# A change to a kernel

A Trainium2 kernel in Tile. Each change is traced through the code before it is run; then its result is given, and at the end why.

## The inputs

From the reference program:

~~~python
D_MODEL = 1024
BATCH = 1
SEQ = 512
DEPTH = 1
CHUNK = 64
GMLP_BLOCK = 128
GMLP_WIDTH = D_MODEL
GMLP_GROUPS = 8
GMLP_GROUP_DIM = GMLP_WIDTH // GMLP_GROUPS
MLSTM_HEADS = 4
MLSTM_HEAD_DIM = 256
MLSTM_WIDTH = MLSTM_HEADS * MLSTM_HEAD_DIM
CONV_K = 4
FFN_DIM = 4 * D_MODEL
EPS = 1e-6
OFF_U = 0
OFF_V = OFF_U + GMLP_WIDTH
OFF_Q = OFF_V + GMLP_WIDTH
OFF_K = OFF_Q + MLSTM_WIDTH
OFF_MV = OFF_K + MLSTM_WIDTH
OFF_O = OFF_MV + MLSTM_WIDTH
OFF_I = OFF_O + MLSTM_WIDTH
OFF_F = OFF_I + MLSTM_HEADS
OFF_GA = OFF_F + MLSTM_HEADS
OFF_GB = OFF_GA + D_MODEL
IN_COLS = OFF_GB + D_MODEL
_first_inputs = first_inputs
_narrow_inputs = first_inputs
DEPTH_2 = 2
HEAD_DIM = 64
A_HEADS = 4
DILATED_PATTERNS = ((128, 1), (512, 4), (2048, 16))
WIN_BLOCK = 64
B_HEADS = 8
MLA_Q_LORA = 384
MLA_KV_LORA = 256
MLA_NOPE = 64
MLA_ROPE = 32
MLA_V = 64
ROPE_THETA = 10000.0
C_HEADS = 4
DIFF_QK = 32
DIFF_V = 64
D_FF = 2816
QUERY_BLOCK = 128
NEG_INF = -1e30
def setup_inputs(seed=0):
    out = dict(first_inputs(seed))
    for name, value in second_inputs(seed + 1).items():
        if name != "x":
            out[name + "_2"] = value
    return out
def setup_inputs(seed=0):
    import zlib
    import numpy as np
    out = dict(_drawn_inputs(seed))
    spreads = {}
    factors = {'conv_b': 6.487,
     'ffn1_norm_2': 8.0,
     'mix_norm_2': 8.0,
     'mla_q_norm_2': 8.0,
     'mla_w_uq_2': 5.788,
     'mla_kv_norm_2': 8.0,
     'diff_lambda_q1_2': 8.0,
     'diff_lambda_k1_2': 8.0,
     'diff_lambda_q2_2': 8.0,
     'diff_lambda_k2_2': 8.0,
     'diff_head_norm_2': 41.789,
     'ffn2_norm_2': 8.0,
     'final_norm_2': 8.061}
    for name, (base, spread) in spreads.items():
        noise = np.random.default_rng([zlib.crc32(name.encode()), seed]).standard_normal(out[name].shape)
        drawn = base * np.exp(spread * noise) if base else spread * noise
        out[name] = __import__('jax').numpy.asarray(drawn.astype(out[name].dtype))
    for name, factor in factors.items():
        out[name] = (out[name] * factor).astype(out[name].dtype)
    return out
~~~

## The kernel

This version passes the check below. Parts that the changes do not touch are left out, as marked.

~~~python
# ... lines 1 to 3 stand in the diff
import concourse.bass as bass
import concourse.tile as tile
from concourse import mybir
from concourse._compat import with_exitstack
F32 = mybir.dt.float32
F32R = mybir.dt.float32r
I32 = mybir.dt.int32
AF = mybir.ActivationFunctionType
ALU = mybir.AluOpType
AX = mybir.AxisListType
PSUM = bass.MemoryType.PSUM
P = 128
T = 512
NT = 4
D = 1024
KT = 8
# ... lines 20 to 22 left out
CYCLE = 1 / 2400.0
FF1 = 4096
FF2 = 2816
NF2 = FF2 // P
# ... lines 27 to 36 left out
NPAR = _n
# ... lines 38 to 61 left out
MIX_ORDER = [6, 7, 0, 1, 2, 3, 4, 5]
# ... lines 63 to 70 left out
GATE = (3.0, 3.0, 1.5, 2.0, 1.5)
NORM = (3.6, 0.4, 1.6, 1.5, 1.2)
INV = (2.5, 1.5)
CHAIN = (4.0, 4.0, 3.3, 4.5)
END = (2.0, 1.0)
EARLY = 4
XLP = (0, 1, 2, 3, 4)
POOL1 = ("q",)
POOL2 = (True, True, False, 3)
# ... lines 80 to 87 stand in the diff
SLOPES = [2.0 ** (-(i + 1)) for i in range(8)]
class Chain:
    def __init__(self, net, gen):
        self.net, self.gen, self.at, self.done = net, gen, net.t, False
        net.chains.append(self)
        self.run()
    def run(self):
        while not self.done and self.at <= self.net.t:
            self.step()
    def step(self):
        try:
            self.at = self.net.t + next(self.gen)
        except StopIteration:
            self.done = True
            self.net.chains.remove(self)
    def finish(self):
        while not self.done:
            self.step()
def drain(gen):
    while True:
        try:
            next(gen)
        except StopIteration as e:
            return e.value
class Net:
    def __init__(self, ctx, tc, a):
        self.tc, self.nc, self.a = tc, tc.nc, a
        nc = self.nc
        pool = lambda name, bufs, **k: ctx.enter_context(tc.tile_pool(name=name, bufs=bufs, **k))
        self.cp = pool("const", 1)
        self.wp = pool("weights", 3)
        self.big = pool("big", SLOTS)
        self.tp = pool("tmp", 7)
        self.sp = pool("small", 4)
# ... lines 122 to 128 stand in the diff
        self.x = self.cp.tile([P, KT, T], F32, name="x")
        nc.sync.dma_start(out=par, in_=a["par"])
        self.ones = self.cp.tile([P, 2], F32, name="ones")
        nc.gpsimd.memset(self.ones, 1.0)
        self.ft = [self.cp.tile([40, P], F32R, name=f"ft{i}") for i in range(2)]
        for t in self.ft:
            nc.gpsimd.memset(t.bitcast(F32), 0.0)
        self.row = self.cp.tile([1, P], F32, name="row")
        nc.gpsimd.memset(self.row, 1.0)
        self.mhalf = self.cp.tile([P, 8], F32, name="mhalf")
        nc.gpsimd.memset(self.mhalf, -0.5)
    def par(self, name, i=0, n=1):
        s = PAR[name][0] + i
        return self.parp[:, s:s + n]
# ... lines 143 to 145 left out
    def slot(self, name, dt=F32R):
        return self.big.tile([P, SLOT], dt, name=name, tag="slot")
    def tmp(self, name, dt=F32, n=T):
        t = self.tp.tile([P, T], dt, name=name, tag="tmp")
        return t if n == T else t[:, :n]
    def tiny(self, name, n=8, tag=None, bufs=None):
        return self.sp.tile([P, n], F32, name=name, tag=tag or f"tiny{n}", **({"bufs": bufs} if bufs else {}))
    def spend(self, us):
        self.t += us
        for c in list(self.chains):
            c.run()
    def in_order(self, phase):
        return self.tc.manual_schedule(engines={getattr(mybir.EngineType, e) for e in ORDERED[phase]}) if ORDERED[phase] else ExitStack()
    def bank(self, tag, name):
        tag = self.small if tag == "small" else tag
        return self.ps.tile([P, T], F32, name=name, tag=tag, bufs=self.psb[tag])
    def split(self, hi, lo, src, pool=False):
        self.nc.scalar.activation(hi, src, AF.Copy)
        (self.nc.gpsimd if pool else self.nc.vector).tensor_tensor(lo, src, hi.bitcast(F32), op=ALU.subtract)
    def split_scaled(self, hi, lo, src, col):
# ... lines 166 to 184 stand in the diff
    def g_gemm(self, out, w, act, k0=0, start=True, stop=True, cols=slice(None)):
        wh, wl = w
        nk = wh.shape[1]
        for k in range(nk):
            xh, xl = act[k0 + k]
            self.mm3(out, wh[:, k, cols], wl[:, k, cols], xh, xl, start and k == 0, stop and k == nk - 1)
            self.spend(3 * T * CYCLE)
            yield
    def gemm_fm(self, *args, **k):
        drain(self.g_gemm(*args, **k))
    def act_slots(self, name, nk):
        out = []
        for i in range(nk):
            s = self.slot(f"{name}{i}")[:, :1024].rearrange("p (s t) -> p s t", s=2)
            out.append((s[:, 0], s[:, 1]))
        return out
# ... lines 201 to 209 left out
        nc.vector.scalar_tensor_tensor(t, src, scale, rb, op0=ALU.mult, op1=ALU.mult)
        nc.scalar.activation(hi, t, AF.Identity, bias=shift)
        nc.vector.scalar_tensor_tensor(lo, t, shift, hi.bitcast(F32), op0=ALU.add, op1=ALU.subtract)
    def g_rsqrt(self, ss, scale, n, tag=None, eps=EPS):
# ... lines 214 to 216 left out
        nc.vector.tensor_scalar(ms, ss, scale, eps, op0=ALU.mult, op1=ALU.add)
# ... lines 218 to 224 left out
    def tok_sum(self, acc, rows=P, what=None, n=1):
        ps = self.bank("small", "toksum")
        what = self.ones[:, 0:1] if what is None else what
# ... lines 228 to 247 left out
            out = self.sp.tile([P, T], F32, name=name, tag="rb", bufs=3)
        nc.scalar.activation(out, pb, AF.Copy)
        return out
    def g_bcast4(self, r, name, **k):
        f8 = self.tiny("f8")
        for h in range(2):
            self.nc.vector.tensor_copy(f8[:, 4 * h:4 * h + 4], r)
        yield NORM[4]
        return (yield from self.g_bcast(f8, name, **k))
    def sq_acc(self, acc, src, first, scale=None):
        nc = self.nc
        if first:
            nc.scalar.activation(acc, src, AF.Square, **({"scale": scale} if scale is not None else {}))
            return
        t = self.tmp("sq")
        nc.scalar.activation(t, src, AF.Square, **({"scale": scale} if scale is not None else {}))
        nc.vector.tensor_tensor(acc, acc, t, op=ALU.add)
    def acc(self, name):
        return self.sp.tile([P, T], F32, name=name, tag="acc", bufs=2)
    def start(self):
# ... lines 268 to 275 left out
        raw = self.tmp("sel")[:40]
        nc.sync.dma_start(out=raw, in_=a["sel"])
        self.raw = self.cp.tile([P, 48], F32, name="modraw")
        self.mod = self.cp.tile([P, 48], F32, name="mod")
        acc = self.acc("acc0")
# ... lines 281 to 291 left out
        xs = self.act_slots("xn", KT)
        outs = [self.bank("g", "slab0"), self.bank("g", "slab1"), self.bank("g", "slab2"), self.bank("s", "slab3"), self.bank("s", "slab4")]
        slab = lambda k: self.load_weights(a["w1s"][k], 5 * P)
        aw, ww, sc1 = {}, {}, {}
        def load(k):
            if k < KT:
                aw[k] = [self.ada_load(t) for t in (8 + k, k)]
# ... lines 299 to 311 left out
        ps, first = self.tok_sum(acc), modulation(0)
# ... lines 313 to 315 left out
        drain(first)
        bc = self.g_bcast4(drain(rs), "rb0", keep=True)
        next(bc)
        next(bc)
        rb = drain(bc)
        for k in range(KT):
            (xh, xl), shift, t = xs[k], self.mod[:, k:k + 1], self.tmp("xr")
            wh, wl = self.split_weights(ww[k], 5, P, pool=True)
# ... lines 324 to 328 left out
            if k + 1 < KT:
                drain(modulation(k + 1))
# ... lines 331 to 341 left out
        self.xs = xs
# ... lines 343 to 364 left out
    def g_gates(self, ps):
        nc = self.nc
        raw = self.slot("c1raw", F32)
# ... lines 368 to 383 left out
        nc.scalar.activation(u, e, AF.Exp, scale=-1.0)
# ... lines 385 to 398 left out
        A = row()
        nc.vector.tensor_tensor_scan(A, mask, cc, 0.0, op0=ALU.add, op1=ALU.max)
        m = u
        nc.vector.tensor_tensor(m, b, A, op=ALU.add)
# ... lines 403 to 446 left out
        outs = [banks[j // 2][:, (j % 2) * 256:(j % 2) * 256 + 256] for j in range(NT)]
# ... lines 448 to 457 left out
    def g_mlstm(self, h, qk, v, gates):
# ... lines 459 to 534 left out
        for k in range(2):
# ... lines 536 to 540 left out
            kk = 2 * h + k
            nc.vector.scalar_tensor_tensor(self.yb[kk], pt, self.par("hng", kk), self.yb[kk], op0=ALU.mult, op1=ALU.mult)
    def ogate(self, kk, o=None, gb=None):
# ... lines 544 to 548 left out
    def mv(self, h):
        nc = self.nc
        outs = self.tm_proj(self.a["w1t"][h], "g", "mv", self.xs)
# ... lines 552 to 557 left out
    def block1_in(self):
# ... lines 559 to 566 left out
        heads, order = [], ExitStack()
# ... lines 568 to 577 left out
        ws, bsb = (self.slot(n, F32)[:, :1024].rearrange("p (g n) -> p g n", g=8) for n in ("ws", "bsb"))
# ... lines 579 to 584 left out
        for n in range(4):
            outs = self.tm_proj(a["w1t"][4 + n], "g", "gv", self.xs)
# ... lines 587 to 591 left out
        norm = Chain(self, self.g_layernorm(v, lng, lnb))
# ... lines 593 to 608 left out
        order = ExitStack()
# ... lines 610 to 622 left out
    def g_layernorm(self, v, gain, shift):
        nc = self.nc
        st = self.tiny("gst", 8).rearrange("p (j n) -> p j n", j=NT)
        for j in range(NT):
            bs = self.sp.tile([P, 2, 6], F32, name="gbst", tag="gbst", bufs=2)
# ... lines 628 to 640 left out
    def block1_rest(self, mg):
        nc, a, x = self.nc, self.a, self.x
        mod = self.mod
        acc = self.acc("acc1")
        s2 = self.tiny("s2", 8)
# ... lines 646 to 655 left out
        norm = self.norm(acc)
        xs = self.act_slots("xm", KT)
# ... lines 658 to 664 left out
        acc = [self.acc("acc2"), self.acc("acc3")]
        fgn = self.tiny("fgn", 8, tag="fgn", bufs=1)
        nc.vector.tensor_tensor(fgn, self.par("final1", 0, 8), self.par("ffn1n0", 0, 8), op=ALU.mult)
        for half in range(2):
            hid = self.act_slots("hid", 16)
# ... lines 670 to 700 left out
            if half:
                nx = self.act_slots("x2", KT)
            for n in range(KT):
                o = self.bank("g", "ff2")
                for i in range(2):
                    self.gemm_fm(o, self.weights(a["w1b"][half, n, i], KT, P), hid, 8 * i, i == 0, i == 1)
                nc.vector.scalar_tensor_tensor(x[:, n], o, mod[:, 40 + n:41 + n], x[:, n], op0=ALU.mult, op1=ALU.add)
                if half:
                    self.split_scaled(nx[n][0], nx[n][1], x[:, n], fgn[:, n:n + 1])
                    self.sq_acc(acc[0], x[:, n], n == 0)
                    self.sq_acc(acc[1], x[:, n], n == 0, scale=self.par("final1", n))
        def gen():
            yield 2.5
            p0, p1 = self.tok_sum(acc[0]), self.tok_sum(acc[1])
            yield 0.6
            r = yield from self.g_rsqrt(p0, 1.0 / D, NT)
            r2 = self.tiny("r2", 4)
            nc.vector.tensor_tensor(r2, p1, r, op=ALU.mult)
            nc.vector.tensor_tensor(r2, r2, r, op=ALU.mult)
            rr = yield from self.g_rsqrt(r2, 1.0 / D, NT)
# ... lines 721 to 734 stand in the diff
        if scale is None:
            nc.vector.tensor_tensor(x[:, n], o, x[:, n], op=ALU.add)
        else:
            nc.vector.scalar_tensor_tensor(x[:, n], o, scale, x[:, n], op0=ALU.mult, op1=ALU.add)
        if nx is not None:
            self.split_scaled(nx[n][0], nx[n][1], x[:, n], self.par(gain, n))
        self.sq_acc(acc, x[:, n], n == 0)
    def norm(self, acc, keep=None):
        def gen():
            yield NORM[0]
            ps = self.tok_sum(acc)
            self.t += 0.6
            yield NORM[1]
            box.r = yield from self.g_rsqrt(ps, 1.0 / D, NT, tag=keep)
            box.rb = yield from self.g_bcast4(box.r, "rb")
# ... lines 750 to 809 stand in the diff
        ps = self.bank("small", "toksum")
        tiles = (2 * half, 2 * half + 1)
        for j in tiles:
            nc.tensor.matmul(ps[:, j:j + 1], acc[:, j * P:(j + 1) * P], self.ones[:, :1], start=True, stop=True)
        self.t += 0.3
        yield 0.3
        r = yield from self.g_rsqrt(ps[:, tiles[0]:tiles[1] + 1], 1.0 / D, 2)
        for h in range(2):
            nc.vector.tensor_copy(f8[:, 4 * h + tiles[0]:4 * h + tiles[1] + 1], r)
        yield END[1]
        pb = yield from self.g_bcast(f8, "rb", keep=True, tiles=tiles)
        rb = self.tmp("rb")[:, :256]
        nc.scalar.activation(rb, pb[:, cols], AF.Copy)
        for engine, first, n in ((nc.vector, 0, 3), (nc.gpsimd, 5, 3), (nc.vector, 3, 2)):
            tiles = slice(first, first + n)
            for t in range(first, first + n):
                y = self.x[:, t, cols]
                engine.tensor_tensor(y, y, pb[:, cols] if engine is nc.vector else rb, op=ALU.mult)
# ... lines 828 to 839 left out
        after = nc.vector.tensor_copy(self.posr, pi)
# ... lines 841 to 864 left out
        nc.vector.tensor_reduce(s, t, axis=AX.X, op=ALU.add)
# ... lines 866 to 872 left out
    def mix(self, l, xs, norm, gain):
# ... lines 874 to 882 left out
        def feature(key, done):
            def run(w):
                o = self.bank("g", key)
                yield from self.g_gemm(o, w, xs)
                yield from done(o)
            return lambda: self.weights(a["w2f"][l, FM2_AT[key]], KT, P, pool=True), run
        def scaled(key, factor=1.0):
            def done(o):
                t = self.tmp("qf")
                nc.vector.scalar_tensor_tensor(t, o, factor, get(norm, "rb"), op0=ALU.mult, op1=ALU.mult)
# ... lines 893 to 901 left out
        def stacked(key, factor, query):
            def done(o):
                t = self.tmp("qf")
                nc.vector.scalar_tensor_tensor(t, o, factor, get(norm, "rb"), op0=ALU.mult, op1=ALU.mult)
# ... lines 906 to 920 left out
        def values(name, src):
            def run(us):
                banks = [self.bank("g", name + "a"), self.bank("g", name + "b")]
                outs = [banks[j // 2][:, (j % 2) * 256:(j % 2) * 256 + 256] for j in range(NT)]
                for j in range(NT):
                    for k in range(KT):
                        wh, wl = us[k // 4]
                        xh, xl = xs[k]
                        s = slice(j * P, (j + 1) * P)
                        self.mm3(outs[j], xh[:, s], xl[:, s], wh[:, k % 4], wl[:, k % 4], k == 0, k == KT - 1)
                        self.spend(3 * 256 * CYCLE)
                        if k % 2:
                            yield
                r = get(norm, "r")
                v = self.wide(name, NT)
                for j in range(NT):
                    split_values(v[j], outs[j], r[:, j:j + 1], 4)
                    yield
                S[name] = v
            return lambda: [self.weights(src[i], 4, 256, True) for i in range(2)], run
        def latent(name, i, n, gn, last):
            def done(o):
# ... lines 943 to 954 left out
        def latent_norm(name, dim):
            yield CHAIN[0]
            box = S[name, "norm"]
# ... lines 958 to 979 left out
        def rotated_key():
            def done(o):
                t = self.tmp("kpt")
                nc.vector.tensor_tensor(t, o, get(norm, "rb"), op=ALU.mult)
                nc.vector.tensor_tensor(t, t, self.rot, op=ALU.mult)
                S["kk"] = [self.act_slots(f"kk{i}", 2) for i in range(2)]
                S["rotation"] = Chain(self, rotation(t))
                yield
            def rotation(t):
                yield CHAIN[3]
                pk = self.bank("g", "krot")
                nc.tensor.matmul(pk, self.c("mrot"), t, start=True, stop=True)
                self.t += 4 * T * CYCLE
                yield 0.2
                for i in range(2):
                    for hh in range(2):
                        rope = slice(64 - 64 * hh, 128 - 64 * hh)
                        hi, lo = S["kk"][i][hh]
# ... lines 998 to 1004 stand in the diff
                nc.gpsimd.tensor_tensor(w[:, :, 64:], raw, w[:, :, :64].bitcast(F32), op=ALU.subtract)
                return w
            def run(w):
                o = self.bank("g", "kpe")
                for k in range(KT):
                    for i in range(2):
                        nc.tensor.matmul(o, w[:, k], xs[k][i], start=k + i == 0, stop=k + i == KT)
                    self.spend(2 * T * CYCLE)
                    yield
                yield from done(o)
            return load, run
        def latent_values():
            def run(w):
                vb = [self.slot(f"vb{j}")[:, :1024] for j in range(NT)]
                ckv = S["ckv"]
                for j in range(NT):
                    o = self.bank("g", "vb")
                    for k in range(2):
                        s = slice(j * P, (j + 1) * P)
                        self.mm3(o, ckv[k][0][:, s], ckv[k][1][:, s], w[0][:, k], w[1][:, k], k == 0, k == 1)
                        self.spend(3 * T * CYCLE)
                        yield
                    split_values(vb[j], o, get(S["ckv", "norm"], "s")[:, j:j + 1], 8)
                S["vb"] = vb
            return lambda: self.weights(a["w2kv"][l], 2, T, pool=True), run
        def latent_qk(pr):
            def run(w):
                wh, wl = w
                wk = [t[:, 0, :256].rearrange("p (k n) -> p k n", k=2) for t in w]
                wq = [t[:, 0, 256:].rearrange("p (k n) -> p k n", k=3) for t in w]
                while pr > 1 and scored[0] < 2 * pr - 2:
                    yield "wait"
                S["rotation"].finish()
                kk = S["kk"][pr % 2]
                ok = self.bank("g", "kb")
                yield from self.g_gemm(ok, wk, S["ckv"])
                kf = self.tmp("kbf")
                nc.vector.tensor_tensor(kf, ok, get(S["ckv", "norm"], "b"), op=ALU.mult)
                for hh in range(2):
                    yield
                    nope = slice(64 * hh, 64 * hh + 64)
                    self.split(kk[hh][0][nope], kk[hh][1][nope], kf[nope], POOL2[0])
                qq = self.act_slots("qq", 2)
                for hh in range(2):
                    oq = self.bank("g", "qb")
                    yield from self.g_gemm(oq, wq, S["cq"], cols=slice(hh * P, (hh + 1) * P))
                    qf = self.tmp("qbf")
                    nc.vector.tensor_tensor(qf, oq, get(S["cq", "norm"], "b")[hh], op=ALU.mult)
                    yield
                    self.split(qq[hh][0], qq[hh][1], qf, POOL2[1])
                S["qq", pr] = qq
                yield
# ... lines 1057 to 1067 left out
        nx = []
        acc = self.acc("acc")
        def output():
            load = lambda n: self.weights(a["w2o"][l, n], KT, P, pool=n < POOL2[3])
            banks, ws = [], [load(0)]
            for n in range(3):
                banks.append(self.bank("g", "wo2"))
                for k in range(KT - 1):
                    while not ready[MIX_ORDER[k]]:
                        yield "wait"
                    wh, wl = ws[n]
                    xh, xl = mixed[MIX_ORDER[k]]
# ... lines 1080 to 1088 left out
            for n in range(3):
                wh, wl = ws[n]
                xh, xl = mixed[MIX_ORDER[k]]
# ... lines 1092 to 1098 left out
        def filler():
            w = jobs[0][0]()
            for i, (_, run) in enumerate(jobs):
                ahead = jobs[i + 1][0]() if i + 1 < len(jobs) else None
# ... lines 1103 to 1107 left out
        def pieces(us):
            owed[0] = min(owed[0] + us, 5.0)
            while owed[0] > 0:
                start = self.t
                if next(fill, "wait") == "wait":
# ... lines 1113 to 1129 left out
        def rest(st, j, p, values, h):
# ... lines 1131 to 1139 left out
            pt, t4 = st["pt"], tr.rearrange("p (b q) -> p b q", b=NT)
# ... lines 1141 to 1222 left out
        def keep(st, i, hh):
            if hh == 0:
                S["pair"] = self.sp.tile([P, T], F32, name="pair", tag="od", bufs=1)
            add_parts(S["pair"], st["out"], hh)
            if hh:
                S["scale", i].finish()
                (nc.gpsimd if i in POOLK else nc.vector).tensor_tensor(S["pair"], S["pair"], S["inverse", i], op=ALU.mult)
                mixed[i] = self.act_slots("mix", 1)[0]
                self.split(*mixed[i], S["pair"], i in POOLK)
                ready[i] = True
# ... lines 1233 to 1282 left out
        for _ in fill:
            pass
        self.small = "t"
        return nx, self.norm(acc)
    def run(self):
        nc, a = self.nc, self.a
        mg = self.block1_in()
        with self.in_order("rest"):
            xs, norm = self.block1_rest(mg)
        for l in range(2):
            xs, norm = self.ffn(xs, norm, 2 * l, f"mixn{l}")
            with self.in_order("mix"):
                xs, norm = self.mix(l, xs, norm, f"ffn2n{l}")
            if l == 0:
                xs, norm = self.ffn(xs, norm, 1, "ffn1n1")
        self.ffn(xs, norm, 3, None)
@with_exitstack
def body(ctx: ExitStack, tc: tile.TileContext, aps):
    Net(ctx, tc, aps).run()
# ... lines 1302 to 1307 stand in the diff
    w = w[:, n * 256:(n + 1) * 256].reshape(2, 4, P, 256)
    return w.transpose(0, 2, 1, 3).reshape(2, P, 1024)
def consts():
    cst = np.zeros((P, NCST), np.float32)
    def put(name, v):
        v = np.asarray(v, np.float32)
        s = CST[name][0]
        cst[:v.shape[0], s:s + v.shape[1]] = v
# ... lines 1316 to 1319 left out
    mult = (d <= 64).astype(int) + ((d % 4 == 0) & (d <= 256)) + (d % 16 == 0)
    put("g", np.where(mult > 0, -np.log(np.maximum(mult, 1)), -NEG))
    sel = np.zeros((40, NT, P), np.float32)
# ... lines 1323 to 1332 left out
    hi = np.float32(math.pi / 2)
# ... lines 1334 to 1342 left out
def layout(I):
    g = lambda n: np.asarray(I[n])
    A = {}
    A["x"] = g("x")[0].T.reshape(KT, P, T).transpose(1, 0, 2).reshape(P, KT * T)
    par = np.zeros((P, NPAR), np.float32)
# ... lines 1348 to 1379 left out
    gate = np.zeros((D, P), np.float32)
    gate[:, 0:4] = w[:, 6 * D:6 * D + 4]
    gate[:, 32:36] = w[:, 6 * D + 4:6 * D + 8]
    slab = np.concatenate([w[:, off["o"]:off["o"] + 256], w[:, off["gb"]:off["gb"] + 256], gate], axis=1)
    A["w1s"] = slab.reshape(KT, P, 640)
    A["w1f"] = _units(np.concatenate([w[:, off[n] + P * i:off[n] + P * i + P] for n, i in FM1], axis=1))
    A["w1t"] = np.stack([_tm(w[:, off["mv"]:off["mv"] + D], h) for h in range(4)]
                        + [_tm(w[:, off["v"]:off["v"] + D], n) for n in range(4)])
    A["lnt"] = np.broadcast_to(np.concatenate([g("gmlp_ln_g")[0], g("gmlp_ln_b")[0]]), (P, 2 * D))
    wsT = g("gmlp_ws")[0].transpose(2, 0, 1).reshape(P, 1024)
    A["wsb"] = np.concatenate([wsT, np.broadcast_to(g("gmlp_bs")[0].reshape(1024), (P, 1024))], axis=1)
    A["w1o"] = _units(g("w_out")[0])
    A["w1a"] = _units(g("w_ff1")[0])
    A["w1b"] = _units(g("w_ff2")[0]).reshape(8, P, 2, 2, 1024).transpose(2, 0, 3, 1, 4)
    pos = g("positions_2")[0]
    A["posr"] = np.broadcast_to(pos, (P, T))
    A["posc"] = pos.reshape(NT, P).T
# ... lines 1397 to 1408 stand in the diff
        pe = w[:, 768 + 640:768 + 672]
        sw = np.concatenate([pe[:, 16:], pe[:, :16]], axis=1)
        C = 768 + 672
        fm.append(_units(np.concatenate([w[:, 0:512], w[:, 768:768 + 640], pe, sw, pe, sw, w[:, C:C + 512]], axis=1)))
        tm.append(np.stack([_tm(w[:, 512:768], 0), _tm(w[:, C + 512:C + 768], 0)]))
        uq = g("mla_w_uq_2")[l].reshape(384, 8, 96)
        n, t = uq[:, :, :64], uq[:, :, 64:]
        s = np.concatenate([t[:, :, 16:], t[:, :, :16]], axis=2)
        uq = np.stack([np.concatenate([n, t, s] if h % 2 == 0 else [t, s, n], axis=2)[:, h] for h in range(8)], axis=1)
        q.append(uq.reshape(3, P, 4, 256).transpose(2, 1, 0, 3).reshape(4, P, 768))
        ukv = g("mla_w_ukv_2")[l].reshape(2, P, 8, 2, 64)
        kk = ukv[:, :, :, 0].reshape(2, P, 4, 128).transpose(2, 1, 0, 3).reshape(4, P, 256)
        vv = ukv[:, :, :, 1].reshape(2, P, 512).transpose(1, 0, 2).reshape(P, 1024)
        q[-1] = np.concatenate([kk, q[-1]], axis=2)
        kv.append(vv)
    A["w2f"], A["w2t"], A["w2qk"] = np.stack(fm), np.stack(tm), np.stack(q)
    A["w2kv"] = np.stack(kv)
    wo = []
    for l in range(2):
        w = g("w_out_2")[l].reshape(KT, P, D)[MIX_ORDER].reshape(D, D)
        wo.append(_units(w))
    A["w2o"] = np.stack(wo)
    return {k: np.ascontiguousarray(v) for k, v in A.items()}
def kernel(**inputs):
# ... lines 1433 to 1439 stand in the diff
        body(tc, aps)
    r = _run(nc, [{f"in_{n}": v for n, v in arrays.items()}], core_ids=[0])
    out = np.asarray(r.results[0]["out"])
    return np.ascontiguousarray(out.reshape(D, T).T)[None]
~~~

## The check

Each version is built for the chip and then run in the instruction-level simulator with its race detector on. The run must end, and the outputs must be finite and agree with the reference within bounds. A version can fail by a data race, a semaphore race, a deadlock, NaN or inf, wrong values, a read of memory that it has not written, or a refusal by the build. The simulator fills memory that was never written with NaN and refuses most reads of bytes that still belong to an earlier tile. Tile gives a tile its slot at its first write; tiles of one tag take their slots in the order in which the code first writes them, while other ready work may be reordered; a deadlock over slots is found when the kernel is built.

## Change 1, to the kernel above

~~~diff
--- before.py
+++ after.py
@@ -1,3 +1,4 @@
+import functools
 import math
 from contextlib import ExitStack
 import numpy as np
@@ -80,8 +81,10 @@
 POOLK = (0, 2, 5)
 DUP = ("avav", "avvv")
 QUADRANTS = ((0, 1, 2), (1, 2, 0), (2, 0, 1), (3, 0, 1))
-WBUFS = (3, 3, 3)
-SLOTS = 28
+WBUFS = (4, 2, 10)
+SLOTS = 25
+CHUNKS = [([0, 1, 2], [3, 4, 5]), ([6, 7, 8], [9, 10, 11]), ([12, 13, 14], [15, 16, 17]), ([18, 19], [20, 21])]
+H = T // 2
 ORDERED = {"start": ("PE", "DVE", "Activation", "SP"), "rest": ("PE",), "gmlp": (), "heads": (), "mix": ("PE",),
            "ffn": ("PE",), "end": ("PE",)}
 LAM_INIT = [0.8 - 0.6 * math.exp(-0.3 * l) for l in range(2)]
@@ -122,7 +125,8 @@
         self.ps = pool("psum", 1, space=PSUM)
         self.psb = {"g": 3, "s": 2, "t": 2, "v": 1}
         self.small = "t"
-        self.t, self.chains = 0.0, []
+        self.t, self.chains, self.open_block = 0.0, [], None
+        self.last_load = None
         cst = self.cp.tile([P, NCST], F32, name="cst")
         par = self.cp.tile([P, NPAR], F32, name="par")
         self.cst, self.parp = cst, par
@@ -166,19 +170,21 @@
         self.nc.scalar.activation(hi, src, AF.Copy, scale=col)
         self.nc.vector.scalar_tensor_tensor(lo, src, col, hi.bitcast(F32), op0=ALU.mult, op1=ALU.subtract)
     def load_weights(self, src, f):
-        raw = self.wp.tile([P, 1024], F32, name="wraw", tag="wraw", bufs=WBUFS[2])
-        self.last_load = self.nc.sync.dma_start(out=raw[:, :f], in_=src[:, :f])
+        raw = self.wp.tile([P, 1024], F32, name="wraw", tag="wraw", bufs=WBUFS[0])
+        with self.tc.issue_after(self.last_load.ins) if self.last_load else ExitStack():
+            self.last_load = self.nc.sync.dma_start(out=raw[:, :f], in_=src[:, :f])
         return raw
     def split_weights(self, raw, nk, n, pool=False):
         f = nk * n
-        lo = self.wp.tile([P, 1024], F32R, name="wlo", tag="wlo", bufs=WBUFS[0])
-        hi = self.wp.tile([P, 1024], F32R, name="whi", tag="whi", bufs=WBUFS[1])
+        lo, hi = self.kilo("wlo"), self.kilo("whi")
         self.split(hi[:, :f], lo[:, :f], raw[:, :f], pool)
         return (hi[:, :f].rearrange("p (k n) -> p k n", k=nk), lo[:, :f].rearrange("p (k n) -> p k n", k=nk))
+    def kilo(self, name, dt=F32R):
+        return self.wp.tile([P, 1024], dt, name=name, tag="w1k", bufs=WBUFS[2])
     def weights(self, src, nk, n, pool=False):
         return self.split_weights(self.load_weights(src, nk * n), nk, n, pool)
-    def mm3(self, out, ah, al, bh, bl, start, stop):
-        mm = self.nc.tensor.matmul
+    def mm3(self, out, ah, al, bh, bl, start, stop, **check):
+        mm = functools.partial(self.nc.tensor.matmul, **check)
         mm(out, ah, bh, start=start, stop=False)
         mm(out, ah, bl, start=False, stop=False)
         mm(out, al, bh, start=False, stop=stop)
@@ -721,14 +727,12 @@
             nc.vector.tensor_tensor(rr, rr, r, op=ALU.mult)
             yield 0.4
             box.rb = yield from self.g_bcast4(rr, "rb2")
-            rb = yield from self.g_bcast4(r, "rbx")
-            for n in range(KT):
-                yield 1.0
-                nc.vector.scalar_tensor_tensor(x[:, n], x[:, n], self.par("final1", n), rb, op0=ALU.mult, op1=ALU.mult)
+            box.rbx = yield from self.g_bcast4(r, "rbx")
             yield 10.0
             yield from self.g_tables()
         box = Chain(self, gen())
-        box.rb = None
+        box.rb = box.rbx = None
+        box.gain = fgn
         return nx, box
     def residual(self, n, o, scale, nx, gain, acc):
         nc, x = self.nc, self.x
@@ -750,60 +754,285 @@
         box = Chain(self, gen())
         box.r = box.rb = None
         return box
+    def sums_of(self, up, down, half, pool):
+        nc = self.nc
+        v = nc.gpsimd if pool else nc.vector
+        th, tl, b = self.slot("th")[:, :1024], self.slot("tl")[:, :1024], self.slot("bs")[:, :1024]
+        u1, u2, d1, d2 = up[:, :H], up[:, H:], down[:, :H], down[:, H:]
+        ta, tb = self.tmp("ta"), self.tmp("tb")
+        t1, t3, t2, t4 = ta[:, :H], ta[:, H:], tb[:, :H], tb[:, H:]
+        nc.scalar.activation(b[:, :H], u1, AF.Copy)
+        v.tensor_tensor(t1, u2, u1, op=ALU.subtract)
+        v.tensor_tensor(t3, d2, u2, op=ALU.add)
+        nc.scalar.activation(b[:, H:3 * H], down, AF.Copy)
+        v.tensor_tensor(t2, d2, t1, op=ALU.add)
+        v.tensor_tensor(t4, d1, t2, op=ALU.subtract)
+        nc.vector.tensor_tensor(b[:, 3 * H:], u1, b[:, :H].bitcast(F32), op=ALU.subtract)
+        nc.vector.tensor_tensor(half, down, b[:, H:3 * H].bitcast(F32), op=ALU.subtract)
+        for i, t in enumerate((ta, tb)):
+            self.split(th[:, i * T:(i + 1) * T], tl[:, i * T:(i + 1) * T], t, pool)
+        out = {n: (th[:, i * H:(i + 1) * H], tl[:, i * H:(i + 1) * H]) for i, n in enumerate(("t1", "t3", "t2", "t4"))}
+        out["b11"] = b[:, :H], b[:, 3 * H:]
+        out["b21"] = b[:, H:2 * H], half[:, :H]
+        out["b22"] = b[:, 2 * H:3 * H], half[:, H:]
+        return out
+    def halves(self, name, n):
+        for i in range((n + 1) // 2):
+            s = self.slot(f"{name}{i}")
+            for j in range(2):
+                yield s[:, j * T:(j + 1) * T]
+    def g_block_weights(self, raw, kh):
+        nc, n = self.nc, kh * P
+        (a21, a22), (a11, a12) = ((r[:, :n], r[:, n:2 * n]) for r in raw)
+        s13, s24 = (self.wp.tile([P, 1024], F32, name=name, tag="ws", bufs=WBUFS[1]) for name in ("s13", "s24"))
+        s1, s3, s2, s4 = s13[:, :n], s13[:, n:2 * n], s24[:, :n], s24[:, n:2 * n]
+        w = {}
+        def two(name, src, pool):
+            t = self.kilo(name)
+            hi, lo = t[:, :n], t[:, n:2 * n]
+            self.split(hi, lo, src, pool)
+            w[name] = tuple(x.rearrange("p (k n) -> p k n", k=kh) for x in (hi, lo))
+        two("a11", a11, False)
+        nc.vector.tensor_tensor(s3, a21, a11, op=ALU.subtract)
+        nc.vector.tensor_tensor(s1, a21, a22, op=ALU.subtract)
+        yield
+        nc.gpsimd.tensor_tensor(s2, a11, s1, op=ALU.subtract)
+        two("s3", s3, True)
+        yield
+        two("s2", s2, True)
+        yield
+        nc.gpsimd.tensor_tensor(s4, a12, s2, op=ALU.subtract)
+        two("a12", a12, False)
+        yield
+        two("a22", a22, False)
+        yield
+        two("s1", s1, True)
+        yield
+        two("s4", s4, True)
+        yield
+        return w
+    def block(self, w, acts, on, between):
+        def product(out, a, b, first):
+            wh, wl = w[a]
+            n = len(acts)
+            for k in range(n):
+                xh, xl = acts[k][b]
+                self.mm3(out, wh[:, k], wl[:, k], xh, xl, first and k == 0, k == n - 1, skip_group_check=True)
+                self.spend(3 * H * CYCLE)
+            between()
+        e = self.bank("g", "e")[:, :H]
+        product(e, "a11", "b11", True)
+        on("e1", e)
+        g = self.bank("s", "g")[:, :H]
+        product(g, "s3", "t3", True)
+        on("g1", g)
+        self.close_block()
+        product(e, "s2", "t2", False)
+        on("e2", e)
+        f = self.bank("v", "f")[:, :H]
+        product(f, "a12", "b21", True)
+        on("f", f)
+        product(g, "a22", "t4", False)
+        on("g2", g)
+        product(e, "s1", "t1", False)
+        on("e3", e)
+        def last():
+            product(e, "s4", "b22", False)
+            on("e4", e)
+        between = lambda: None
+        self.open_block = last
+    def close_block(self):
+        last, self.open_block = self.open_block, None
+        if last:
+            last()
     def ffn(self, xs, norm, which, gain):
-        nc, a = self.nc, self.a
-        hid = self.act_slots("hid", NF2)
+        nc, a, x = self.nc, self.a, self.x
         order = ExitStack()
         order.enter_context(self.in_order("ffn"))
-        for i in range(NF2):
-            if i == 2:
-                order.close()
-            og, ou = self.bank("g", "gate"), self.bank("g", "up")
-            self.gemm_fm(og, self.weights(a["w2g"][which, i, 0], KT, P), xs)
-            self.gemm_fm(ou, self.weights(a["w2g"][which, i, 1], KT, P), xs)
-            while norm.rb is None:
-                norm.step()
-            rb = norm.rb
-            t, u = self.tmp("t"), self.tmp("u")
-            nc.vector.tensor_tensor(t, og, rb, op=ALU.mult)
-            nc.scalar.activation(t, t, AF.Silu)
-            nc.vector.tensor_tensor(u, ou, rb, op=ALU.mult)
-            nc.vector.tensor_tensor(t, t, u, op=ALU.mult)
-            self.split(hid[i][0], hid[i][1], t)
-        nx = self.act_slots("xs", KT) if gain else None
+        acts = []
+        def operands():
+            while norm.rb is None or which == 0 and norm.rbx is None:
+                yield 0.3
+            gains = norm.gain if which == 0 else self.par(("ffn1n0", "ffn2n0", "ffn1n1", "ffn2n1")[which], 0, KT)
+            half = self.halves("xhalf", 4)
+            for k in range(4):
+                t = [self.tmp("xr"), self.tmp("xr")]
+                for i in range(2):
+                    kk = k + 4 * i
+                    nc.vector.scalar_tensor_tensor(t[i], x[:, kk], gains[:, kk:kk + 1], norm.rb, op0=ALU.mult, op1=ALU.mult)
+                    if which == 0:
+                        nc.vector.scalar_tensor_tensor(x[:, kk], x[:, kk], self.par("final1", kk), norm.rbx, op0=ALU.mult, op1=ALU.mult)
+                acts.append(self.sums_of(*t, next(half), k % 2 == 1))
+                yield 0.5
+        operands = Chain(self, operands())
+        hidden, hid, half, pairs = {}, {}, None, []
+        partner = {i: (c, j) for c, (k1, k2) in enumerate(CHUNKS) for j in range(len(k1)) for i in (k1[j], k2[j])}
+        def keep(i, h):
+            nonlocal half
+            hidden[i] = h
+            c, j = partner[i]
+            k1, k2 = CHUNKS[c]
+            if k1[j] in hidden and k2[j] in hidden:
+                if j == 0:
+                    half = self.halves("hhalf", len(k1))
+                    hid[c] = []
+                pairs.append((c, hidden.pop(k1[j]), hidden.pop(k2[j])))
+                if c < len(CHUNKS) - 1:
+                    combine()
+        def combine():
+            while pairs:
+                c, h1, h2 = pairs.pop(0)
+                hid[c].append(self.sums_of(h1, h2, next(half), False))
+                if not gain and c == len(CHUNKS) - 1:
+                    s = self.tmp("b12", F32R)
+                    nc.scalar.activation(s[:, :H], h1[:, H:], AF.Copy)
+                    nc.vector.tensor_tensor(s[:, H:], h1[:, H:], s[:, :H].bitcast(F32), op=ALU.subtract)
+                    hid[c][-1]["b12"] = s[:, :H], s[:, H:]
+        class Plain:
+            def __init__(me, i):
+                me.i = i
+            def load(me):
+                return [self.load_weights(a["w2g"][which, me.i, u], 1024) for u in range(2)]
+            def prepare(me, raw):
+                out = []
+                for r in raw:
+                    out.append(self.split_weights(r, KT, P))
+                    yield
+                return out
+            def run(me, w, between):
+                og, ou = self.bank("g", "gate"), self.bank("g", "up")
+                for n, (o, u) in enumerate(((og, w[1]), (ou, w[0]))):
+                    for k, _ in enumerate(self.g_gemm(o, u, xs)):
+                        if k % 3 == 2:
+                            between()
+                while norm.rb is None:
+                    norm.step()
+                t, u = self.tmp("t"), self.tmp("u")
+                nc.vector.tensor_tensor(t, og, norm.rb, op=ALU.mult)
+                nc.scalar.activation(t, t, AF.Silu)
+                nc.vector.tensor_tensor(u, ou, norm.rb, op=ALU.mult)
+                nc.vector.tensor_tensor(t, t, u, op=ALU.mult)
+                keep(me.i, t)
+        class Up:
+            def __init__(me, i):
+                me.i = i
+            load = Plain.load
+            def prepare(me, raw):
+                return self.g_block_weights(raw, 4)
+            def run(me, w, between):
+                operands.finish()
+                t, u = self.tmp("t"), self.tmp("u")
+                def on(what, o):
+                    if what == "e1":
+                        nc.scalar.activation(t[:, :H], o, AF.Copy)
+                    elif what == "g1":
+                        nc.scalar.activation(u[:, H:], o, AF.Copy)
+                    elif what == "e2":
+                        nc.scalar.activation(u[:, :H], o, AF.Copy)
+                    elif what == "f":
+                        nc.vector.tensor_tensor(t[:, :H], o, t[:, :H], op=ALU.add)
+                        nc.scalar.activation(t[:, :H], t[:, :H], AF.Silu)
+                    elif what == "g2":
+                        nc.vector.tensor_tensor(u[:, :H], o, u[:, :H], op=ALU.add)
+                    elif what == "e3":
+                        nc.vector.tensor_tensor(u[:, H:], o, u[:, H:], op=ALU.add)
+                    else:
+                        nc.scalar.activation(t[:, H:], o, AF.Silu)
+                        nc.vector.tensor_tensor(t, t, u, op=ALU.mult)
+                        keep(me.i, t)
+                self.block(w, acts, on, between)
+        nx = [None] * KT
         acc = self.acc("acc")
-        units = (8, 8, 6)
-        for n in range(KT if gain else KT - 1):
-            o = self.bank("g", "down")
-            k0 = 0
-            for i, nk in enumerate(units):
-                self.gemm_fm(o, self.weights(a["w2d"][which, n, i], nk, P), hid, k0, i == 0, i == 2)
-                k0 += nk
-            self.residual(n, o, 0.5, nx, gain, acc)
+        def finished(n):
+            if gain:
+                if n == 0:
+                    nx[:] = self.act_slots("xs", KT)
+                self.split_scaled(nx[n][0], nx[n][1], x[:, n], self.par(gain, n))
+            self.sq_acc(acc, x[:, n], n == 0)
             if not gain:
-                nc.scalar.activation(self.x[:, n], self.x[:, n], AF.Copy, scale=self.par("final2", n))
+                nc.scalar.activation(x[:, n], x[:, n], AF.Copy, scale=self.par("final2", n))
+        class Down:
+            def __init__(me, c, m):
+                me.c, me.m, me.kh = c, m, len(CHUNKS[c][0])
+            def load(me):
+                src = a[f"w2d{me.kh}"][which, me.c if me.kh == 3 else 0, me.m]
+                return [self.load_weights(src[i], 2 * me.kh * P) for i in range(2)]
+            def prepare(me, raw):
+                return self.g_block_weights(raw, me.kh)
+            def run(me, w, between):
+                n1, n2 = 2 * me.m, 2 * me.m + 1
+                left, right = slice(0, H), slice(H, T)
+                where = {"e1": (n1, left), "g1": (n2, right), "e2": (n2, left), "f": (n1, left), "g2": (n2, left),
+                         "e3": (n2, right), "e4": (n1, right)}
+                def on(what, o):
+                    n, cols = where[what]
+                    nc.vector.scalar_tensor_tensor(x[:, n, cols], o, 0.5, x[:, n, cols], op0=ALU.mult, op1=ALU.add)
+                    if what == "e4" and me.c == len(CHUNKS) - 1:
+                        finished(n1)
+                        finished(n2)
+                self.block(w, hid[me.c], on, between)
+                combine()
+        class End(Down):
+            def prepare(me, raw):
+                out = []
+                for r in raw:
+                    out.append(self.split_weights(r, 2 * me.kh, P))
+                    yield
+                return out
+            def run(me, w, between):
+                h = hid[me.c]
+                for half in range(2):
+                    cols = slice(H * half, H * half + H)
+                    act = [p[b] for b in (("b11", "b21"), ("b12", "b22"))[half] for p in h]
+                    outs = []
+                    for n in range(2):
+                        o = self.bank("g", "down")[:, :H]
+                        self.gemm_fm(o, w[1 - n], act)
+                        outs.append(o)
+                        if half + n == 0:
+                            self.close_block()
+                    end = Chain(self, self.g_end(half, cols, outs, acc))
+                end.finish()
+        first = CHUNKS[0]
+        plain = [first[0][0], first[1][0]]
+        ups = [[Up(i) for j in range(len(k1)) for i in (k1[j], k2[j]) if i not in plain] for k1, k2 in CHUNKS]
+        downs = [[Down(c, m) for m in range(4)] for c in range(len(CHUNKS))]
+        if not gain:
+            downs[-1][-1] = End(len(CHUNKS) - 1, 3)
+        items = [Plain(i) for i in plain] + ups[0]
+        for c in range(1, len(CHUNKS) - 1):
+            items += ups[c][:1] + downs[c - 1] + ups[c][1:]
+        items += ups[-1] + downs[-2] + downs[-1]
+        raws = [items[0].load(), items[1].load()]
+        w = drain(items[0].prepare(raws[0]))
+        for n, item in enumerate(items):
+            if n + 2 < len(items):
+                raws.append(items[n + 2].load())
+            ahead, done = (items[n + 1].prepare(raws[n + 1]) if n + 1 < len(items) else iter(())), []
+            def between():
+                if not done:
+                    try:
+                        next(ahead)
+                    except StopIteration as e:
+                        done.append(e.value)
+            item.run(w, between)
+            while not done:
+                between()
+            w = done[0]
+        self.close_block()
         if gain:
-            return nx, self.norm(acc, keep="rkeep")
-        ws = [self.weights(a["w2d"][which, KT - 1, i], nk, P) for i, nk in enumerate(units)]
-        order.enter_context(self.in_order("end"))
-        for half in range(2):
-            o, cols = self.bank("g", "down")[:, :256], slice(256 * half, 256 * half + 256)
-            act = [(xh[:, cols], xl[:, cols]) for xh, xl in hid]
-            k0 = 0
-            for i, nk in enumerate(units):
-                self.gemm_fm(o, ws[i], act, k0, i == 0, i == 2)
-                k0 += nk
-            end = Chain(self, self.g_end(half, cols, o, acc))
-        end.finish()
+            norm = self.norm(acc, keep="rkeep")
         order.close()
-    def g_end(self, half, cols, o, acc):
+        return (nx, norm) if gain else None
+    def g_end(self, half, cols, outs, acc):
         nc = self.nc
-        x, gain = self.x[:, KT - 1, cols], self.par("final2", KT - 1)
-        nc.vector.scalar_tensor_tensor(x, o, 0.5, x, op0=ALU.mult, op1=ALU.add)
-        t = self.tmp("sq")[:, :256]
-        nc.scalar.activation(t, x, AF.Square)
-        nc.scalar.activation(x, x, AF.Copy, scale=gain)
-        nc.vector.tensor_tensor(acc[:, cols], acc[:, cols], t, op=ALU.add)
+        for n, o in zip((KT - 2, KT - 1), outs):
+            x, gain = self.x[:, n, cols], self.par("final2", n)
+            nc.vector.scalar_tensor_tensor(x, o, 0.5, x, op0=ALU.mult, op1=ALU.add)
+            t = self.tmp("sq")[:, :256]
+            nc.scalar.activation(t, x, AF.Square)
+            nc.scalar.activation(x, x, AF.Copy, scale=gain)
+            nc.vector.tensor_tensor(acc[:, cols], acc[:, cols], t, op=ALU.add)
         f8 = self.tiny("f8")
         nc.gpsimd.memset(f8, 0.0)
         yield END[0]
@@ -998,7 +1227,7 @@
                         self.split(hi[rope], lo[rope], pk[rope])
                     yield 1.5
             def load():
-                w = self.wp.tile([P, KT, P], F32R, name="wpe", tag="wlo", bufs=WBUFS[0])
+                w = self.kilo("wpe").rearrange("p (k n) -> p k n", k=KT)
                 raw = self.load_weights(a["w2f"][l, FM2_AT["kpe"]], KT * P)
                 raw = raw.rearrange("p (k n) -> p k n", k=KT)[:, :, :64]
                 nc.scalar.activation(w[:, :, :64], raw, AF.Copy)
@@ -1302,6 +1531,13 @@
 def _units(w):
     K, N = w.shape
     return w.reshape(K // P, P, N // P, P).transpose(2, 1, 0, 3).reshape(N // P, P, K)
+def _blocks(w):
+    w = w.reshape(-1, P, 4, 2, P)
+    out = []
+    for k1, k2 in CHUNKS:
+        c = np.stack([w[k1], w[k2]])[:, :, :, :, ::-1]
+        out.append(c.transpose(3, 4, 2, 0, 1, 5).reshape(4, 2, P, -1))
+    return out
 def _fm(v):
     return np.asarray(v).reshape(-1, P).T
 def _tm(w, n):
@@ -1397,12 +1633,11 @@
     gate, up, down = [], [], []
     for l in range(2):
         for f in ("ffn1", "ffn2"):
-            gate.append(np.stack([_units(g(f"{f}_w_gate_2")[l]), _units(g(f"{f}_w_up_2")[l])], axis=1))
-            d = np.zeros((8, P, 3, 1024), np.float32)
-            d.reshape(8, P, 3072)[:, :, :FF2] = _units(g(f"{f}_w_down_2")[l])
-            down.append(d.transpose(0, 2, 1, 3))
+            gate.append(np.stack([_units(g(f"{f}_w_up_2")[l]), _units(g(f"{f}_w_gate_2")[l])], axis=1))
+            down.append(_blocks(g(f"{f}_w_down_2")[l]))
     A["w2g"] = np.stack(gate)
-    A["w2d"] = np.stack(down)
+    for kh in (2, 3):
+        A[f"w2d{kh}"] = np.stack([np.stack([d for d in one if d.shape[-1] == 2 * kh * P]) for one in down])
     fm, tm, q, kv = [], [], [], []
     for l in range(2):
         w = g("w_in_2")[l]
@@ -1433,7 +1668,7 @@
     import concourse.bacc as _bacc
     from concourse.bass_utils import run_bass_kernel_spmd as _run
     arrays = layout(inputs)
-    nc = _bacc.Bacc("TRN2", target_bir_lowering=False, num_devices=1)
+    nc = _bacc.Bacc("TRN2", target_bir_lowering=False, num_devices=1, dynamic_dma_scratch_size=256)
     aps = {n: nc.dram_tensor(f"in_{n}", v.shape, mybir.dt.from_np(v.dtype), kind="ExternalInput").ap() for n, v in arrays.items()}
     aps["out"] = nc.dram_tensor("out", (KT, P, T), F32, kind="ExternalOutput").ap()
     with tile.TileContext(nc, schedule_with_timeline_sim=True) as tc:
~~~

### Trace

1. The hunks in order.
 - Import of `functools`.
 - `WBUFS=(4,2,10)`, `SLOTS=25`, `CHUNKS`, `H=256`.
 - `open_block` and `last_load` initial values.
 - `load_weights` (tag `wraw`, 4 buffers, `issue_after`); `split_weights` and `kilo` (tag `w1k`, 10 buffers); `mm3` with `**check`.
 - First norm: the `final1` scaling leaves the generator, `rbx` and `gain` go on the box.
 - `sums_of`, `halves`, `g_block_weights`, `block`, `close_block`; `ffn` rewritten; `g_end` now takes two outputs.
 - `wpe` moves to `w1k`.
 - `_blocks`, swapped order in `w2g`, new `w2d2`/`w2d3`.
 - `dynamic_dma_scratch_size=256`.

2. Is the seven-product algebra right? s1=a21-a22, s2=a11-a21+a22, s3=a21-a11, s4=a12-a11+a21-a22. t1=b12-b11, t2=b22+b12-b11, t3=b22+b12, t4=b21-b22-b12+b11.
 - e1+f = a11·b11+a12·b21.
 - e4: a11 collects b11+(b22+b12-b11)-b22 = b12, a12 collects b22, and a21 and a22 cancel.
 - e2+g2: a11 cancels, a21 gives b11, a22 gives b21.
 - g1+e3: a21 gives b12, a22 gives b22.
 All four outputs are correct, and `where` and `Up.on` place them accordingly.

3. Do layouts match? `gate.append` puts up first, so `raw[0]` is up (a21, a22) and `raw[1]` is gate. `Plain.run` uses `(og, w[1]), (ou, w[0])`, which agrees. `_blocks` gives (2,kh,P,4,2,P), reverses the output pair, and transposes to (4,2,P,2·kh·128), so `src[0]` is row n2. `sums_of`: b holds u1 hi, d1 hi, d2 hi, u1 lo, and `half` holds d1 lo, d2 lo. The `out` names match these columns.

4. PSUM. e lives in tag "g" (3), g in "s" (2), f in "v" (1). The open block keeps one e while the next block opens a second: 2 of 3. Only the first product of each bank has `start=True`; later ones add where the bits are set. The Trainium skill's PSUM page states that a synchronised read in the middle of a group is allowed, and that `first_mm` clears only its own bank. No other group shares that bank.

5. `w1k` ring, seven per block in the order a11, s3, s2, a12, a22, s1, s4. Counted as if the buffers were taken in strict rotation, tile j of block n+1 takes the place of allocation 7n+j-3. On that count j=2 needs the previous s4, used in `last()`; `close_block()` runs after g1, and s2 is made in the `between` after e2. j=3 needs this block's a11, used in e1; j=6 needs a12, used in f, and is made after e3. No wait points forward.
 `wraw`: the load of item n+2 reuses item n's raws, which were prepared while n-1 ran. `ws`: s13 and s24 are last read by the previous "s1" and "s4" splits.

6. `big` slots: operands 4·3+2=14, a three-pair chunk 9+2=11, total 25. During the Plain items xs (8) and operands (14) make 22; the first pair is combined after the second Plain item's matmuls have read xs. Chunk 1's first combine comes after Down(0,3)'s `last`, so chunk 0 is free. Chunk 3 is combined after Down(2,0), whose block closed the last Up, so the operands are free. It fits exactly, and no other slot user is printed in this phase except the `xs` of `finished`, which come after the operands are free, and possibly `g_tables`, which is left out.

7. `tmp`, 7 slots. Worst in Up: partner t, pending t and u, new t and u is 5, u dies at the multiply, and `ta`/`tb` make at most 7. Last chunk: four hidden tiles, `ta`, `tb` and `b12` make 7; pair 2 needs only tiles whose readers stand earlier.

8. `operands.finish()` would spin if `norm.rb` or `rbx` were None. The first Plain steps `norm` until rb, and the second Plain spends 16·0.64 = 10.2 µs, running the norm chain on to `rbx`. This holds unless the hidden yields are very long.

9. Space: `w1k`, `wraw` and `ws` make 16 tiles of 4 KiB against 9 before, +28 KiB; three slots fewer and a smaller DMA scratch give roughly as much back. `SLOT` and the other tiles are left out, so no total can be formed. `skip_group_check` and `dynamic_dma_scratch_size` are builder arguments whose rules are not printed. The printed DMAs are on the sync queue.

10. `End.run`. `split_weights(r, 4, P)` gives four K tiles 18, 19, 20, 21; `act` lists b11 of both pairs, then b21. For half 1 it is b12 and b22, and b12 is written in `combine` when `not gain`. `w[1-n]` picks n1 then n2. Block m=2 is closed after the first product, and `finished(4)`, `finished(5)` add to `acc` before `g_end`. Numerically sound.

11. Does the `g_end` chain of half 0 run to its end? `end` is rebound by half 1, and `end.finish()` loops `while not self.done: self.step()` on that one chain. Half 0's chain moves only through `spend`. The removed code gave it 22 K tiles of 0.64 µs in half 1, about 14 µs. Now half 1 has two gemms of four tiles, 8·0.64 = 5.12 µs.
 From its creation at t0 the chain yields `END[0]`=2.0, so it steps at t0+2.56; there `self.t += 0.3` and `yield 0.3` set it to 3.16, and the next spend is at 3.50. Then `g_rsqrt`, then `END[1]`=1.0, then `g_bcast`, and only after those the `tensor_tensor` onto `x`. Spends remain at 4.14, 4.78 and 5.42.

12. How much do the hidden yields cost? The lines of `g_rsqrt` and `g_bcast` are left out. The printed users of `NORM` take indices 0, 1 and 4; 1.6 and 1.5 are left for such waits, and `start` calls `next(bc)` twice, showing a yield inside `g_bcast` after `NORM[4]`. With 1.6 in `g_rsqrt` the chain resumes at 5.42, yields 1.0, and is due at 6.42 with no spend left. Even without any `g_rsqrt` yield, `g_bcast` is entered at 4.78 and may wait at most 0.64.

13. Does anything later advance it? Half 1's `finish` adds `self.t += 0.3` but never calls `c.run()` on others. Then come `iter(())`, `close_block()`, `order.close()`, and `return None`; `Net.run` and `body` end there. No printed line finishes half 0's chain. Its columns 0 to 255 would then lack the final scaling and their store, so half of `out` stays as never written, which the simulator fills with NaN. No wait depends on it, so the run itself would end.

14. Weighing. Algebra, layouts, rings and banks close. The strongest suspicion is the abandoned first end chain: five microseconds of spend against at least 3.3 of printed waits plus hidden ones. It is contingent on the unseen yields, but the printed constants point to a chain left unfinished. The forecast is NaN in the output's first token half. Should the hidden waits be short, the version would pass, with the `big` pool at exactly 25 slots as the tightest access, closed by `combine` standing after the block that frees the chunk.

Verdict before the run: it produces NaN or inf (chance of passing: 46 in 100).

### Result

The version produced NaN or inf.

~~~text
output 0 (1, 512, 1024): relative error nan (under 2e-2 is asked for); farthest at (0, 0, 0): nan for -9.45158576965332; 262144 of 524288 elements are not finite
~~~

## Trying a fix

Steps 11 to 13 found this fault: 262144 elements are 256 tokens times 1024 features, and (0, 0, 0) lies in token half 0, whose `g_end` chain `End.run` abandons when `end` is rebound. It must be finished; doing so just before rebinding keeps half 0 ahead of half 1.

~~~diff
--- before.py
+++ after.py
@@ -992,4 +992,6 @@
                         if half + n == 0:
                             self.close_block()
+                    if half:
+                        end.finish()
                     end = Chain(self, self.g_end(half, cols, outs, acc))
                 end.finish()
~~~

Half 0's chain now runs through its scaling and output before half 1's chain exists, and the old call finishes half 1. No tile is added; the remaining half 0 matmuls follow half 1's gemms, which do not depend on them, so no waiting cycle is visible. The two halves use disjoint columns. What remains is a wrong value that NaN hid, or a conflict in the left-out tail of `g_end`; both look unlikely. Chance of passing: 88 in 100.

The patched version passed the check.

The run confirms the cure: half 0's chain is finished before half 1's starts; it was not run on a chip. It gives up half 0's remaining steps overlapping half 1's residual lines in emission order. "No tile is added" is false: `self.tmp("rb")` of half 0 is now emitted. That the chain reaches its output rests on left-out lines. `operands.finish()` would spin if `norm.rbx` were still None in the first of these `ffn` calls; the passing run shows that it was not.

## Why change 1 failed

The rule comes from the code: a generator emits only what is stepped, and `finish` steps only its own chain. No printed line that a later `finish` steps calls `run` on the others. Before the change the same single `end.finish()` was protected by 22 K tiles of 0.64 µs, 14.08 µs, in half 1. A chip would be harmed too, since the missing instructions are absent from the program (not run).

The trace in hindsight. The forecast was right. Step 11 decided it, with step 13 closing the escape. Recounted, its spends hold: 0.64 up to 2.56, then 3.50, 4.14, 4.78, 5.42 after the added 0.3, and 8 × 0.64 = 5.12 against 22 × 0.64 = 14.08.

The 3.16 of step 11 is false. `self.at = self.net.t + next(self.gen)` reads `self.net.t` before the generator adds its 0.3, so the chain is due at 2.86, which the clock already shows, and `run` steps it again at once. The times of step 12 are too late for the same reason: with 1.6 in `g_rsqrt` the chain resumes at 4.78 and is due at 5.78, still after the last spend, and without any such yield `g_bcast` is entered at 4.14 and may wait at most 1.28. The conclusion of both steps stands.

Step 5 says "No wait points forward" after counting blocks alone. `End.prepare` makes its third and fourth `w1k` tiles in the `between` after g1, before `close_block()`. By the step's own count the third takes the place of s4 of `Down(3, 1)`, which `last()` has yet to read, so that wait would point forward. The matmuls of `last()` need no tile of `End`, so it closes no cycle, and the patched version builds.

Step 12 rested on left-out lines of `g_rsqrt` and `g_bcast`, and step 13 on a store that is not printed. The failing result fits both, and the patched version, which only adds a forced finish of half 0's chain, passes with the same algebra, rings and slots of steps 2 to 10.

To carry over. When work is shortened behind generators that advance with spent time, check that every generator created in a loop reaches its end, not only the one the last rebinding holds: either by an explicit finish, or because the time that the shortened work still spends covers all its waits.
